# A change to a kernel

A Trainium2 kernel in raw Bass. Each change is traced through the code before it is run; then its result is given, and at the end why.

## The inputs

From the reference program:

~~~python
D_MODEL = 1024
BATCH = 1
SEQ = 512
DEPTH = 2
N_MIXERS = 2
N_CONV = (DEPTH + 1) // 2
N_ATTN = DEPTH // 2
CONV_WIDTH = 31
N_HEADS = 8
HEAD_DIM = D_MODEL // (2 * N_HEADS)
V_DIM = 2 * HEAD_DIM
Q_BLOCK = 128
NUM_BUCKETS = 32
MAX_EXACT = NUM_BUCKETS // 2
MAX_DISTANCE = 128
D_FF = int(math.ceil(8 * D_MODEL / 3 / 256) * 256)
PLE_DIM = 256
EPS = 1e-6
CHUNK = 64
A_HEADS = 8
A_HEAD_DIM = 64
A_WIDTH = A_HEADS * A_HEAD_DIM
IDX_HEADS = 8
IDX_DIM = 64
TOPK_MAX = 256
B_WIDTH = 512
B_GROUPS = 8
SHORT_CONV = 3
C_WIDTH = 512
POOL_WINDOWS = (2, 4, 8, 16)
C_GROUPS = len(POOL_WINDOWS)
C_GROUP_DIM = C_WIDTH // C_GROUPS
D_HEADS = 8
D_NOPE = 64
D_ROPE = 32
D_V = 64
Q_LORA = 384
KV_LORA = 256
ROPE_BASE = 10000.0
D_FF_2 = 2816
FFN_CONV = 3
LN_EPS = 1e-5
RMS_EPS = 1e-6
DN_ALPHA = (2 * DEPTH) ** 0.25
DN_BETA = (8 * DEPTH) ** -0.25
NEG = -1e30
EVEN_IN = sum(EVEN_SIZES)
EVEN_OUT = A_WIDTH + B_WIDTH
ODD_SIZES = (C_WIDTH, Q_LORA, KV_LORA, D_ROPE)
N_ODD = DEPTH // 2
def setup_inputs(seed=0):
    out = dict(first_inputs(seed))
    for name, value in second_inputs(seed + 1).items():
        if name != "x":
            out[name + "_2"] = value
    return out
def setup_inputs(seed=0):
    import zlib
    import numpy as np
    out = dict(_drawn_inputs(seed))
    spreads = {}
    factors = {'attn_lambda_k2': 2.992,
     'ple_norm_g': 3.713,
     'ada_b_2': 3.18,
     'ln_mix_g_2': 3.728,
     'ln_mix_b_2': 3.979,
     'ln_ffn_g_2': 3.982,
     'ln_ffn_b_2': 4.013,
     'q_norm_g_2': 8.0,
     'w_uq_2': 4.317,
     'kv_norm_g_2': 8.0}
    for name, (base, spread) in spreads.items():
        noise = np.random.default_rng([zlib.crc32(name.encode()), seed]).standard_normal(out[name].shape)
        drawn = base * np.exp(spread * noise) if base else spread * noise
        out[name] = __import__('jax').numpy.asarray(drawn.astype(out[name].dtype))
    for name, factor in factors.items():
        out[name] = (out[name] * factor).astype(out[name].dtype)
    return out
~~~

## The kernel

This version passes the check below. Parts that the changes do not touch are left out, as marked.

~~~python
import math
from contextlib import ExitStack
import concourse.bass as bass
import numpy as np
from concourse import mybir
F32 = mybir.dt.float32
F32R = mybir.dt.float32r
ALU = mybir.AluOpType
ACT = mybir.ActivationFunctionType
AX = mybir.AxisListType
P = 128
S = 512
D = 1024
DC = D // P
NB = S // P
FF = 2816
FC = FF // P
HC = FC // 2
CONV = 31
SIDE = 10
PLE = 256
HEADS = 8
LAMBDA_INIT = 0.8 - 0.6 * math.exp(-0.3)
BUCKETS = 32
DN_ALPHA = 4 ** 0.25
EPS_RMS, EPS_LN = 1e-6, 1e-5
NEG = -1e30
TAKEN = -3e38
TOPK = 128
QL, KVL, ROPE, NOPE = 384, 256, 32, 64
QK_DIM = NOPE + ROPE
WINDOWS = (2, 4, 8, 16)
RING = 4
HI_RING = 2
BANKS = 4
SLOT = 2048
PARAM_WIDTHS = [
# ... lines 38 to 48 left out
N_PARAMS = _n
CONST_WIDTHS = [("ident", P), ("flip", P), ("ones", P), ("ones64", P), ("rot", QK_DIM), ("key_rot", QK_DIM), ("key_move", QK_DIM), ("chunkmask", P),
# ... lines 51 to 55 left out
N_CONSTS = _n
LATE_WIDTH = HEADS * P + 2 * S
WIDTHS = {"ple0": 10 * P, "ple1": 10 * P, "e_keyw": DC * 136}
UNSPLIT = ("o_pool", "o_uq", "o_ukv")
# ... lines 60 to 62 left out
    def stage(name, slots, tiles_of_slot, transfers=1):
        nonlocal tiles, splits
        stages[name] = (len(loads), slots, tiles)
        for j in range(slots):
            loads.append(transfers)
            tiles += tiles_of_slot
            tiles_after.append(tiles)
            splits += name not in UNSPLIT
            split_no.append(0 if name in UNSPLIT else splits)
            down = name.startswith("down")
            width.append(HC * P if down else DC * 160 if (name, j) == ("o_in", 4) else WIDTHS.get(name, SLOT))
    def ffn(n):
        for part in "ab":
            stage(f"up{n}{part}", HC, 2, 2)
            stage(f"down{n}{part}", DC, 1)
# ... lines 78 to 106 left out
    def __init__(self, first, counter=None, unroll=0):
        self.first, self.counter, self.unroll = first, counter, unroll
    def at(self, f):
        if self.counter is None:
            return f(self.first)
        return f(self.first) + self.counter * (f(self.first + self.unroll) - f(self.first))
def run_steps(engine, n, body, unroll=4, peel=0, tail=0):
    for j in range(min(peel, n)):
        body(Step(j))
    turns = (n - peel - tail) // unroll
    if turns > 1:
        with engine.Fori(0, turns) as i:
            for s in range(unroll):
                body(Step(peel + s, i, unroll))
    else:
        turns = 0
    for j in range(peel + turns * unroll, n):
        body(Step(j))
class Tally:
    def __init__(self):
        self.seen = {}
    def next(self, sem, n=1):
        self.seen[sem.name] = self.seen.get(sem.name, 0) + n
        return self.seen[sem.name]
    def take(self, sem, n):
        return self.next(sem, n) - n
class Chain:
    def __init__(self, engine, sem):
        self.engine, self.sem = engine, sem
        self.base = self.local = 0
        self.per, self.step_base = 0, 0
    def begin(self, per):
        self.base += self.local
        self.local, self.per = 0, per
    def step(self, st):
        assert self.local in (0, self.per), self.local
        self.local = 0
        self.step_base = st.at(lambda j: j * self.per)
    def end(self, n):
        assert self.local == self.per, self.local
        self.base += n * self.per
        self.local = self.step_base = 0
    def __call__(self, instruction, open_=0):
        instruction.then_inc(self.sem, 1)
        self.local += 1
        self.engine.wait_ge(self.sem, self.base + self.step_base + self.local - open_)
def build(nc, a, out):
    stages, landed_due, tiles_after, split_no, slot_width = plan_slots()
    n_slots = len(slot_width)
    with ExitStack() as ctx:
        place = [-(-nc.sbuf_base // 32) * 32]
        def region(floats, *tensors):
            made = [nc.alloc_sbuf_tensor_at(name, [P, n_], dt, offset=place[0] + 4 * at) for name, at, n_, dt in tensors]
            place[0] += -(-4 * floats // 32) * 32
            return made if len(made) > 1 else made[0]
        def sb(name, width, dt=F32):
            return region(width, (name, 0, width, dt))
        def sem(name):
            return ctx.enter_context(nc.semaphore(name))
# ... lines 166 to 179 left out
        ps = ctx.enter_context(nc.psum_tensor("ps", [P, 8, S], F32))
        bias_rows = nc.dram_tensor("bias_rows", [HEADS, 640], F32).ap()
        def chunk(t, c, n=1):
            return t[:, c * S:(c + n) * S]
        def pcol(name, i=0):
            at = PARAM_AT[name] + i
            return par[:, at:at + 1]
        def pcol_at(name, st, f):
            if st.counter is None:
                return pcol(name, f(st.first))
            return par[:, bass.ds(st.at(lambda j: PARAM_AT[name] + f(j)), 1)]
        def chunk_at(t, st, f):
            if st.counter is None:
                return chunk(t, f(st.first))
            return t[:, bass.ds(st.at(lambda j: f(j) * S), S)]
        def const(name, width=None):
            at = CONST_AT[name]
            return con[:, at:at + (width or dict(CONST_WIDTHS)[name])]
        ident, flip, ones, ones64 = const("ident"), const("flip"), const("ones"), const("ones64")
        rot, chunkmask, negdist = const("rot"), const("chunkmask"), const("negdist")
        key_rot, key_move = const("key_rot"), const("key_move")
        eps_rms, eps_ln = con[:, CONST_AT["eps"]:CONST_AT["eps"] + 1], con[:, CONST_AT["eps"] + 1:CONST_AT["eps"] + 2]
        sq = [chunk(tmp, 0), chunk(tmp, 1)]
        sum1, sum2 = chunk(tmp, 2), chunk(tmp, 3)
        rinv = [chunk(tmp, 4), chunk(tmp, 5)]
        act_tmp = [chunk(tmp, 6), chunk(tmp, 7)]
        ada_acc = arena[:, 0:6 * D]
        ada_slot = [arena[:, (6 + s) * D:(7 + s) * D] for s in range(2)]
        conv_out = arena[:, 0:DC * S]
        WP = sum((b + 1) * P for b in range(NB))
# ... lines 210 to 215 left out
        MAPS = {
# ... lines 217 to 220 left out
        def cut(t, at, n_):
            return t[:, at:at + n_]
        pt_even = [cut(p_sb, 0, 512), cut(p_sb, 512, 384), cut(p_sb, 896, 256), cut(p_sb, 1152, 128)]
        pt_rest = [cut(p_sb, 1280, 384), cut(p_sb, 1664, 256), cut(p_sb, 1920, 128)]
        TURNED = {
# ... lines 226 to 229 left out
        def probs(kind, g, comp, b):
            at = comp * WP + p_off[b]
            return MAPS[kind][g % 2][:, at:at + (b + 1) * P]
        def probs_t(kind, g, kc):
            return TURNED[kind][g % 2][kc]
        PADW = CONV - 1 + S
# ... lines 236 to 240 left out
        E_Q, E_K, E_QI, E_KI, E_CV, E_SC = 0, 4, 8, 12, 13, 17
        e_pad = act[:, 20 * S:20 * S + 2 + S]
        index_w = small[:, 0:32]
        index_raw = rinv[0]
        POOLW = 16 + S
        pool_in = [act[:, 16 * S + g * POOLW:16 * S + (g + 1) * POOLW] for g in range(4)]
# ... lines 247 to 267 left out
        stat_done = sem("stat_done")
# ... lines 269 to 274 left out
        var_done = sem("var_done")
        rinv_done = sem("rinv_done")
        t_ready = sem("t_ready")
        hi_done = sem("hi_done")
# ... lines 279 to 294 left out
        d_chain, a_chain = sem("d_chain"), sem("a_chain")
        qk_normed = sem("qk_normed")
        ln_done = sem("ln_done")
        bias_in = sem("bias_in")
        bias_mm = sem("bias_mm")
# ... lines 300 to 317 left out
        def q_chunk(c):
            return chunk(act, c)
        def head_rows(h_, width):
            return slice(64 * (h_ % 2), 64 * (h_ % 2) + 64)
        def tok(b):
            return slice(b * P, (b + 1) * P)
        ATT = {
# ... lines 325 to 338 left out
            def load(name, sources, unroll=4):
                k0, slots, _ = stages[name]
                def body(st):
                    s = (k0 + st.first) % RING
                    if k0 + st.first >= RING:
                        sp.wait_ge(tile_done, st.at(lambda j: tiles_after[k0 + j - RING]))
                    for dst, src in sources(st, raw[s]):
                        sp.dma_start(dst, src).then_inc(landed[s], 16)
                run_steps(sp, slots, body, unroll, peel=4)
            def columns(w, st, f, width=256):
                w = w.rearrange("(c p) n -> p c n", p=P)
                if st.counter is None:
                    return w[:, :, f(st.first):f(st.first) + width]
                return w[:, :, bass.ds(st.at(f), width)]
            def k_by(slot, kc, width):
                return slot[:, 0:kc * width].rearrange("p (c n) -> p c n", c=kc)
            def plain(w, at=0, kc=DC, width=256):
                return lambda st, slot: [(k_by(slot, kc, width), columns(w, st, lambda j: at + j * width, width))]
            def pair(wa, wb, at_a=0, at_b=0, kb=DC):
                def f(st, slot):
                    return [
                        (k_by(slot[:, 0:DC * P], DC, P), columns(wa, st, lambda j: at_a + j * P, P)),
                        (k_by(slot[:, DC * P:], kb, P), columns(wb, st, lambda j: at_b + j * P, P)),
                    ]
                return f
            def ffn(i, gate, up, dn, at_b=0):
                for z, part in enumerate("ab"):
                    first = z * HC * P
                    load(f"up{i}{part}", pair(gate, up, first, at_b + first))
                    load(f"down{i}{part}", plain(dn[first:first + HC * P], 0, HC, P))
# ... lines 369 to 390 left out
            def key_and_w(st, slot):
                to = slot[:, 0:DC * 136].rearrange("p (c n) -> p c n", c=DC)
                wr = w.rearrange("(c p) n -> p c n", p=P)
                return [(to[:, :, 0:64], wr[:, :, 2048:2112]), (to[:, :, 64:128], wr[:, :, 2048:2112]),
                        (to[:, :, 128:136], wr[:, :, 2112:2120])]
# ... lines 396 to 407 left out
            def odd_in(st, slot):
                width = 256 if st.first < 4 else 160
                return [(k_by(slot, DC, width), w2[:, :, st.first * 256:st.first * 256 + width])]
# ... lines 411 to 421 left out
        def _(pe):
# ... lines 423 to 425 left out
            def slot_of(name, st):
                k0 = stages[name][0]
                k = k0 + st.first
                pe.wait_ge(w_ready, st.at(lambda j: split_no[k0 + j]))
                return w_hi[k % HI_RING], w_lo[k % RING]
            def raw_slot(name, j=0):
                k = stages[name][0] + j
                pe.wait_ge(landed[k % RING], landed_due[k])
                return raw[k % RING]
            def open_tile(t0, st, per, i):
                t = lambda j: t0 + per * j + i
                pe.wait_ge(tile_used, st.at(lambda j: t(j) + 1))
                return ps[:, t(st.first) % BANKS]
            def product(bank, w, x, start, stop):
                pe.matmul(bank, w[0], x[0], start=start, stop=False)
                pe.matmul(bank, w[0], x[1], start=False, stop=False)
                return pe.matmul(bank, w[1], x[0], start=False, stop=stop)
            def halves(pair_, f):
                return f(pair_[0]), f(pair_[1])
            def xu(k):
                return chunk(u_hi, k), chunk(u_lo, k)
            def plain_cols(w, i, k):
                return halves(w, lambda t: t[:, k * 256 + i * P:k * 256 + (i + 1) * P])
            def pair_cols(w, i, k):
                return halves(w, lambda t: t[:, i * DC * P + k * P:i * DC * P + (k + 1) * P])
            PLAIN = ("pw2", "qk", "wo", "e_index", "e_qk", "e_gate", "e_out", "o_in", "o_out")
# ... lines 452 to 454 left out
                def body(st):
                    w = slot_of(name, st)
                    for i in range(2):
                        bank = open_tile(t0, st, 2, i)
                        for k in range(kc[i]):
                            mm = product(bank, cols(w, i, k), x[i](k), k == 0, k == kc[i] - 1)
                        mm.then_inc(tile_done, 1)
                    if behind:
                        behind(st.first)
# ... lines 464 to 479 left out
            def rest(name, body, count):
                turns = count // 4
                if turns > 1:
                    with pe.Fori(0, turns) as i:
                        for s in range(4):
                            body(Step(1 + s, i, 4))
                else:
                    turns = 0
                for j in range(1 + 4 * turns, 1 + count):
                    body(Step(j))
# ... lines 490 to 492 left out
                def body(st):
                    w = slot_of(name, st)
                    bank = open_tile(t0, st, 1, 0)
                    for k in range(HC):
                        if k in (0, HC - 1):
                            pe.wait_ge(x_ready, x0 + (HC - 1 if k == 0 else HC))
                        mm = product(bank, halves(w, lambda t: t[:, k * P:(k + 1) * P]),
                                     (chunk(act_hi, k), chunk(act_lo, k)), k == 0, k == HC - 1)
                    mm.then_inc(tile_done, 1)
                run_steps(pe, DC, body, 4)
            def rms_stat(adds=9):
                n.take(squared, DC)
                pe.wait_ge(summed, n.next(summed, adds))
                pe.matmul(ps[:, 4], ones, sum2, start=True, stop=True).then_inc(stat_done, 1)
            def ln_stat():
                n.take(squared, DC)
                pe.wait_ge(summed, n.next(summed, 18))
                pe.matmul(ps[:, 4], ones, sum1, start=True, stop=True).then_inc(stat_done, 1)
                pe.matmul(ps[:, 5], ones, sum2, start=True, stop=True).then_inc(stat_done, 1)
            def mod_vector(half):
                if half == 0:
                    pe.wait_ge(ada_summed, n.next(ada_summed))
                for c in range(24 * half, 24 * half + 24):
                    mm = pe.matmul(ps[:, 6, c:c + 1], ada_acc[:, c * P:(c + 1) * P], ones[:, 0:1], start=True, stop=True)
                if half:
                    mm.then_inc(mod_done, 1)
            def values(name):
                t0 = stages[name][2]
                def body(st):
                    w = slot_of(name, st)
                    for i in range(2):
                        bank = open_tile(t0, st, 2, i)
                        for b in range(2):
                            for k in range(DC):
                                mm = product(bank[:, b * 256:(b + 1) * 256],
                                             halves(xu(k), lambda t: t[:, tok(2 * i + b)]),
                                             halves(w, lambda t: t[:, k * 256:(k + 1) * 256]), k == 0, k == DC - 1)
                        mm.then_inc(tile_done, 1)
                run_steps(pe, stages[name][1], body, 4)
            def attention(kind):
                spec = ATT[kind]
                G, C = spec["heads"], spec["comps"]
# ... lines 535 to 591 left out
                def stat(g):
                    pe.wait_ge(squared, n.next(squared))
                    if g > 0:
                        pe.wait_ge(ln_done, n.next(ln_done))
                    pe.matmul(ps[:, 3], ones, sq[g % 2], start=True, stop=True).then_inc(stat_done, 1)
                turned_at = 2 * HEADS * {"diff": 0, "dsa": 1, "mla": 2}[kind]
# ... lines 598 to 610 left out
                if spec["norm"]:
                    n.next(ln_done)
            pe.wait_ge(bias_in, n.next(bias_in))
            pe.matmul(ps[0:HEADS, 6], v_sb[0:BUCKETS + 1, 0:HEADS], v_sb[0:BUCKETS + 1, 8:520], start=True, stop=True)
# ... lines 615 to 621 left out
            for i in range(2):
# ... lines 623 to 635 left out
                def head_sums(j):
                    for t in (2 * j, 2 * j + 1):
                        pe.wait_ge(squared, n.next(squared))
                        if t >= 2:
                            pe.wait_ge(ln_done, n.next(ln_done))
                        pe.matmul(ps[:, 4 + t % 2], ones64, sq[t % 2], start=True, stop=True).then_inc(stat_done, 1)
                stage_gemm("qk", behind=lambda j: head_sums(j - 1) if j >= 1 else None)
                head_sums(7)
                n.next(ln_done, 2)
                values("v")
                pe.wait_ge(qk_normed, 16)
# ... lines 647 to 757 left out
        def _(dve):
# ... lines 759 to 761 left out
            def read_tile(st, f):
                dve.wait_ge(tile_done, st.at(lambda j: f(j) + 1))
                return ps[:, f(st.first) % BANKS]
            def one_tile(t):
                return read_tile(Step(0), lambda _: t)
            def sums_begin(ln):
                dve.memset(sum2, 0.0).then_inc(summed, 1)
                if ln:
                    dve.memset(sum1, 0.0).then_inc(summed, 1)
                return n.take(summed, 18 if ln else 9), n.take(squared, DC)
            def sums_add(st, base, src, ln):
                s0, q0 = base
                if ln:
                    dve.wait_ge(summed, st.at(lambda j: s0 + 2 + 2 * j))
                    dve.tensor_tensor(sum1, sum1, src, ALU.add).then_inc(summed, 1)
                dve.wait_ge(squared, st.at(lambda j: q0 + j + 1))
                if not ln:
                    dve.wait_ge(summed, st.at(lambda j: s0 + 1 + j))
                dve.tensor_tensor(sum2, sum2, sq[st.first % 2], ALU.add).then_inc(summed, 1)
            def low(t, hi, lo, count):
                dve.wait_ge(hi_done, count)
                dve.tensor_tensor(lo, t, hi.bitcast(F32), ALU.subtract).then_inc(x_ready, 1)
            def low_u(c, count, t=None):
                low(sq[c % 2] if t is None else t, chunk(u_hi, c), chunk(u_lo, c), count)
            def rms_apply(gain, gain_at):
                i0, x0 = n.take(hi_done, DC), n.take(x_ready, DC)
                n.take(t_ready, DC)
                dve.wait_ge(rinv_done, n.next(rinv_done))
                for c in range(DC + 1):
                    if c < DC:
                        if c >= 2 or x0:
                            dve.wait_ge(x_ready, x0 + max(c - 1, 0))
                        dve.scalar_tensor_tensor(sq[c % 2], chunk(h, c), pcol(gain, gain_at + c), rinv[0],
                                                 ALU.mult, ALU.mult).then_inc(t_ready, 1)
                    if c >= 1:
                        low_u(c - 1, i0 + c)
            def ln_apply(src, gain, gain_at, last=False):
# ... lines 799 to 801 left out
                dve.wait_ge(mean_done, n.next(mean_done))
                link(dve.tensor_tensor(rinv[1], mean, mean, ALU.mult))
                link(dve.scalar_tensor_tensor(var, ps[:, 5], 1.0 / D, rinv[1], ALU.mult, ALU.subtract))
                link(dve.tensor_scalar(var, var, 0.0, None, ALU.max))
                dve.sem_inc(var_done, 1)
                dve.wait_ge(rinv_done, n.next(rinv_done))
                for c in range(DC + 1):
                    if c < DC:
# ... lines 810 to 815 left out
                        link(dve.tensor_tensor(t, chunk(src, c), mean, ALU.subtract))
                        dve.scalar_tensor_tensor(t, t, pcol(gain, gain_at + c), rinv[0],
                                                 ALU.mult, ALU.mult).then_inc(xn_ready, 1)
                    if c >= 1 and not last:
                        low_u(c - 1, i0 + c)
            def residual(name, bias=None, gate=None, first=True, sums=True):
                t0 = stages[name][2]
                ln = gate is not None
                base = sums_begin(ln) if sums else None
                link.begin(1 if ln and first else 0)
                def body(st):
                    link.step(st)
                    bank = read_tile(st, lambda j: t0 + j)
                    hc = chunk_at(h, st, lambda j: j)
                    if ln:
                        g = mod[:, gate + st.first:gate + st.first + 1] if st.counter is None else \
                            mod[:, bass.ds(st.at(lambda j: gate + j), 1)]
                        if first:
                            t = act_tmp[st.first % 2]
                            link(dve.tensor_scalar(t, bank, g, None, ALU.mult))
                            dve.scalar_tensor_tensor(hc, hc, DN_ALPHA, t, ALU.mult, ALU.add).then_inc(tile_used, 1)
                        else:
                            dve.scalar_tensor_tensor(hc, bank, g, hc, ALU.mult, ALU.add).then_inc(tile_used, 1)
                        if sums:
                            dve.wait_ge(tile_used, st.at(lambda j: BANKS + t0 + j + 1))
                    elif bias is not None:
                        dve.scalar_tensor_tensor(hc, bank, pcol_at(bias, st, lambda j: j), hc,
                                                 ALU.add, ALU.add).then_inc(tile_used, 1)
                    else:
                        dve.tensor_tensor(hc, bank, hc, ALU.add).then_inc(tile_used, 1)
                    if sums:
                        sums_add(st, base, hc, ln)
                run_steps(dve, DC, body, 4)
                link.end(DC)
# ... lines 850 to 869 left out
                def body(st):
                    link.step(st)
                    bank = read_tile(st, lambda j: t0 + 2 * j + 1)
                    dve.wait_ge(act_done, st.at(lambda j: a0 + j + 1))
                    t = sq[st.first % 2]
                    dve.wait_ge(x_ready, st.at(lambda j: x0 + j))
                    dve.tensor_tensor(t, act_tmp[st.first % 2], bank, ALU.mult).then_inc(t_ready, 1)
                    dve.wait_ge(t_ready, st.at(lambda j: y0 + j + 1))
                    dve.sem_inc(tile_used, 2)
                    low(t, chunk_at(act_hi, st, lambda j: j), chunk_at(act_lo, st, lambda j: j), st.at(lambda j: i0 + j + 1))
                    ada_step(i, st, jj)
# ... lines 881 to 888 left out
            def up_conv_stage(i, layer, part):
# ... lines 890 to 893 left out
                def body(st):
                    link.step(st)
                    par_ = st.first % 2
                    tiles = [(act_tmp[par_], z), (rinv[par_], FC + z)]
                    banks = [read_tile(st, lambda j: t0 + 2 * j), read_tile(st, lambda j: t0 + 2 * j + 1)]
                    dve.wait_ge(act_done, st.at(lambda j: a0 + 3 * j + 2))
# ... lines 900 to 907 left out
                    dve.wait_ge(x_ready, st.at(lambda j: x0 + j))
                    dve.tensor_tensor(sq[par_], act_tmp[par_], rinv[par_], ALU.mult).then_inc(t_ready, 1)
                    low(sq[par_], chunk_at(act_hi, st, lambda j: j), chunk_at(act_lo, st, lambda j: j), st.at(lambda j: i0 + j + 1))
                link.begin(4)
# ... lines 912 to 919 left out
                def body(st):
                    link.step(st)
                    bank = read_tile(st, lambda j: t0 + 2 * j + 1)
                    dve.wait_ge(act_done, st.at(lambda j: a0 + j + 1))
                    t = act_tmp[st.first % 2]
                    link(dve.tensor_tensor(t, t, bank, ALU.mult))
                    hc = chunk_at(h, st, lambda j: j)
                    dve.tensor_tensor(hc, hc, t, ALU.add).then_inc(tile_used, 2)
                    if sums:
                        sums_add(st, base, hc, False)
                run_steps(dve, DC, body, 4)
                link.end(DC)
            def mod_stage(layer):
                link.begin(0)
                dve.wait_ge(mod_done, n.next(mod_done))
                m = mod[:, layer * 48:(layer + 1) * 48]
                at = PARAM_AT["ada_b"] + layer * 48
                link(dve.tensor_tensor(m, ps[:, 6, 0:48], par[:, at:at + 48], ALU.add))
                link(dve.tensor_scalar(m[:, 8:24], m[:, 8:24], 1.0, None, ALU.add))
                link(dve.tensor_scalar(m[:, 32:48], m[:, 32:48], 1.0, None, ALU.add))
                dve.sem_inc(mod_ready, 1)
            def attention(kind):
# ... lines 942 to 949 left out
                def reciprocals(g):
                    dve.wait_ge(exp_done, e0 + (g + 1) * 4 * C)
                    if g > 0:
                        dve.wait_ge(scaled, s0 + 4 * g)
                    if C == 2:
                        if g > 0:
                            dve.wait_ge(mixed, 4 * g)
                        link(dve.reciprocal(rowinv[:, 4:8], rowsum[:, 4:8]))
                        link(dve.tensor_scalar(rowinv[:, 4:8], rowinv[:, 4:8], lam[:, 6:7], None, ALU.mult))
                    dve.reciprocal(rowinv[:, 0:4], rowsum[:, 0:4]).then_inc(inv_done, 1)
                def mix(g):
                    for b in range(NB):
                        dve.wait_ge(scaled, s0 + 4 * g + b + 1)
                        dve.scalar_tensor_tensor(probs(kind, g, 0, b), probs(kind, g, 1, b), rowinv[:, 4 + b:5 + b],
                                                 probs(kind, g, 0, b), ALU.mult, ALU.add).then_inc(mixed, 1)
                for g in range(G + 4 if norm else G + 3):
# ... lines 966 to 1002 left out
                    if norm and 0 <= g - 3 < G:
                        dve.wait_ge(rinv_done, n.next(rinv_done))
                        o = act_tmp[(g - 3) % 2]
                        dve.scalar_tensor_tensor(o, o, lam[:, 7:8], rinv[(g - 3) % 2], ALU.mult, ALU.mult).then_inc(t_ready, 1)
            dve.wait_ge(inputs_landed, 64)
            dve.memset(v_sb[BUCKETS:BUCKETS + 1, 0:HEADS], NEG).then_inc(bias_in, 1)
# ... lines 1009 to 1057 left out
            ln_apply(conv_out, "conv_ln_g", 0)
            residual("pw2", bias="conv_b_pw2")
            for i in range(2):
                rms_apply("ffn_norm_g", i * DC)
# ... lines 1062 to 1076 left out
                for j in range(9):
# ... lines 1078 to 1080 left out
                    if j >= 1:
                        for t in (2 * j - 2, 2 * j - 1):
                            dve.wait_ge(rinv_done, n.next(rinv_done))
                            dve.scalar_tensor_tensor(chunk(act, t), chunk(act, t), pcol("q_norm_g" if t < 8 else "k_norm_g"),
                                                     rinv[t % 2], ALU.mult, ALU.mult).then_inc(qk_normed, 1)
                t0 = stages["v"][2]
                vv = v_sb[:].rearrange("p (b n) -> p b n", b=NB)
# ... lines 1088 to 1126 left out
            def topk_rounds(count):
                for _ in range(min(count, len(rounds))):
                    b, r = rounds.pop(0)
                    nk = (b + 1) * P
                    sc = scores[b][:, 0:nk]
                    link(dve.max(best, sc))
                    link(dve.match_replace(sc, best, sc, TAKEN))
                    if r == TOPK // 8 - 1:
                        m = masks[:, b * S:b * S + nk]
                        link(dve.tensor_scalar(m, sc, TAKEN, 1.0, ALU.is_equal, ALU.subtract))
                        link(dve.tensor_scalar(m, m, -NEG, None, ALU.mult))
                        link(dve.tensor_tensor(m[:, nk - P:nk], m[:, nk - P:nk], chunkmask, ALU.add))
# ... lines 1139 to 1199 left out
            for i in range(5):
                if i in (0, 3):
                    dve.wait_ge(rinv_done, n.next(rinv_done))
                dve.scalar_tensor_tensor(lat[i], lat[i], pcol("lat_g", i), rinv[0 if i < 3 else 1],
                                         ALU.mult, ALU.mult).then_inc(lat_ready, 1)
            sums_of = [tmp[:, 2 * S:2 * S + POOLW], tmp[:, 6 * S:6 * S + POOLW]]
# ... lines 1206 to 1274 left out
            def low_halves(name, first, last):
                k0 = stages[name][0]
                def body(st):
                    j = first + st.first
                    at = lambda x: k0 + first + x
                    r, width = (k0 + j) % RING, slot_width[k0 + j]
                    pool.wait_ge(w_rounded, st.at(lambda x: split_no[at(x)]))
                    pool.tensor_tensor(w_lo[r][:, 0:width], raw[r][:, 0:width], w_hi[(k0 + j) % HI_RING][:, 0:width].bitcast(F32),
                                       ALU.subtract).then_inc(w_ready, 1)
                run_steps(pool, last - first, body, 4, tail=1 if name == "o_in" else 0)
            def normalise(kind):
                for g in range(HEADS):
                    inverses[0] += 1
                    pool.wait_ge(inv_done, inverses[0])
                    for b in range(NB):
                        m = probs(kind, g, 0, b)
                        pool.tensor_scalar(m, m, rowinv[:, b:b + 1], None, ALU.mult).then_inc(scaled, 1)
            def side_sums(c):
                acc = side_acc[c % 2]
                for i in range(1, SIDE):
                    m = c * (SIDE - 1) + i - 1
                    pool.wait_ge(side_ready, c * SIDE + i + 1)
                    if m:
                        pool.wait_ge(side_added, m)
                    pool.tensor_tensor(acc, acc, side_prod[m % 3], ALU.add).then_inc(side_added, 1)
            low_halves("pw1", 0, 2)
            for c in range(DC):
                if c < DC - 2:
                    low_halves("pw1", c + 2, c + 3)
                else:
                    low_halves("pw2", c + 2 - DC, c + 3 - DC)
                side_sums(c)
            low_halves("pw2", 2, 4)
            for name, (_, slots, _) in stages.items():
                if name in UNSPLIT or name in ("pw1", "pw2"):
                    continue
                if name in ("wo", "e_out", "o_out"):
                    low_halves(name, 0, 2)
                    normalise({"wo": "diff", "e_out": "dsa", "o_out": "mla"}[name])
                    low_halves(name, 2, slots)
                else:
                    low_halves(name, 0, slots)
        @block.scalar
        def _(sc):
            n = Tally()
            link = Chain(sc, a_chain)
            def tile_ready(st, f):
                sc.wait_ge(tile_done, st.at(lambda j: f(j) + 1))
                return ps[:, f(st.first) % BANKS]
            def squares(wait, src, ln, loop=True):
                s0 = n.take(summed, 18 if ln else 9)
                def body(st):
                    wait(st)
                    if loop or st.first >= 2:
                        sc.wait_ge(summed, st.at(lambda j: s0 + (2 * j if ln else j)))
                    sc.activation(sq[st.first % 2], chunk_at(src, st, lambda j: j), ACT.Square).then_inc(squared, 1)
                if loop:
                    run_steps(sc, DC, body, 4)
                else:
                    for c in range(DC):
                        body(Step(c))
            def split(k):
                st, f = (Step(0), lambda _: k) if isinstance(k, int) else k
                slot = f(st.first)
                if slot >= n_slots or split_no[slot] == 0:
                    return
                if slot >= HI_RING:
                    sc.wait_ge(tile_done, st.at(lambda j: tiles_after[f(j) - HI_RING]))
                sc.wait_ge(landed[slot % RING], st.at(lambda j: landed_due[f(j)]))
                width = slot_width[slot]
                sc.activation(w_hi[slot % HI_RING][:, 0:width], raw[slot % RING][:, 0:width], ACT.Copy).then_inc(w_rounded, 1)
            def split_after(name, st):
                k0 = stages[name][0]
                split((st, lambda j: k0 + j + HI_RING))
            def high(dst, src):
                sc.activation(dst, src, ACT.Copy).then_inc(hi_done, 1)
            def residual(name, ln, per=2):
                t0 = stages[name][2]
                def wait(st):
                    if st.first >= per and st.first % per == 0:
                        split_after(name, Step(st.first // per - 1))
                    sc.wait_ge(tile_used, BANKS + t0 + st.first + 1)
                squares(wait, h, ln, loop=False)
                split_after(name, Step(DC // per - 1))
            def splits(name):
                for j in range(stages[name][1]):
                    split_after(name, Step(j))
            def inverse_root(src, scale, eps, to, done=rinv_done, mark=None):
                link(sc.activation(to, src, ACT.Ln, bias=eps, scale=scale))
                if mark is not None:
                    sc.sem_inc(mark, 1)
                sc.activation(to, to, ACT.Exp, scale=-0.5).then_inc(done, 1)
            def rms():
                link.begin(0)
                sc.wait_ge(stat_done, n.next(stat_done))
                inverse_root(ps[:, 4], 1.0 / D, eps_rms, rinv[0])
                n.take(x_ready, DC)
                for c in range(DC):
                    sc.wait_ge(t_ready, n.next(t_ready))
                    high(chunk(u_hi, c), sq[c % 2])
            def ln(eps, finish, last=False):
                link.begin(0)
                sc.wait_ge(stat_done, n.next(stat_done, 2))
                sc.activation(sum1, ps[:, 4], ACT.Copy, scale=1.0 / D).then_inc(mean_done, 1)
                sc.wait_ge(var_done, n.next(var_done))
                inverse_root(sum2, 1.0, eps, rinv[0])
                for c in range(DC):
                    sc.wait_ge(xn_ready, n.next(xn_ready))
                    finish(c, act_tmp[c % 2])
            def operand(c, src, func, bias, scale=1.0):
                if c >= 2:
                    sc.wait_ge(x_ready, n.seen.get(x_ready.name, 0) - 1)
                n.next(x_ready)
                sc.activation(sq[c % 2], src, func, bias=bias, scale=scale)
                sc.activation(chunk(u_hi, c), src, func, bias=bias, scale=scale).then_inc(hi_done, 1)
            def to_mixer(c, sh, scl):
                operand(c, chunk(h, c), ACT.Identity, mod[:, sh + c:sh + c + 1], mod[:, scl + c:scl + c + 1])
            def dn_finish(shift_name, at, sh, scl):
                def f(c, xn):
                    hc = chunk(h, c)
                    if sh is None:
                        sc.activation(hc, xn, ACT.Identity, bias=pcol(shift_name, at + c)).then_inc(h_out, 1)
                    else:
                        link(sc.activation(hc, xn, ACT.Identity, bias=pcol(shift_name, at + c)))
                        to_mixer(c, sh, scl)
                return f
            def gates(name, func, which, biased=False):
                t0 = stages[name][2]
                def body(st):
                    bank = tile_ready(st, lambda j: t0 + 2 * j + which)
                    sc.wait_ge(tile_used, st.at(lambda j: BANKS + t0 + 2 * j - 2))
                    bias = pcol_at("conv_b_pw1", st, lambda j: DC + j) if biased else con[:, CONST_AT["zero"]:CONST_AT["zero"] + 1]
                    sc.activation(act_tmp[st.first % 2], bank, func, bias=bias).then_inc(act_done, 1)
                return body
            def ada_load(layer, st, jj):
                first = jj(st.first)
                s_ = first % 4
                for kk in range(2):
                    if first >= 1:
                        sc.wait_ge(ada_used, st.at(lambda j: 2 * (layer * 24 + jj(j) - 1) + kk + 1))
                    at = st.at(lambda j: (jj(j) - s_) // 4 * D)
                    cols = slice(at, at + D) if st.counter is None else bass.ds(at, D)
                    rows = a["ada_w"][layer][(2 * s_ + kk) * P:(2 * s_ + kk + 1) * P]
                    sc.dma_start(ada_slot[kk], rows[:, cols]).then_inc(ada_landed[kk], 16)
            def swiglu(i, part):
# ... lines 1420 to 1424 left out
                def body(st):
                    gate(st)
                    split_after(name, st)
                    sc.wait_ge(t_ready, st.at(lambda j: y0 + j + 1))
                    high(chunk_at(act_hi, st, lambda j: j), sq[st.first % 2])
                    ada_load(i, st, jj)
# ... lines 1431 to 1433 left out
            def conv_taps(i, layer, part):
                name = f"up{i}{part}"
                t0 = stages[name][2]
                y0 = n.take(t_ready, HC)
                n.take(x_ready, HC)
                h0 = n.take(h_ready, HC)
                z = 0 if part == "a" else HC
                sc.wait_ge(tile_used, BANKS + t0)
                def body(st):
                    for k, (y, at) in enumerate([(act_tmp[st.first % 2], z), (rinv[st.first % 2], FC + z)]):
                        bank = tile_ready(st, lambda j: t0 + 2 * j + k)
                        tap = pcol_at("ffn_conv_w", st, lambda j: layer * 132 + (at + j) * 3 + 2)
                        sc.activation(y, bank, ACT.Copy, scale=tap).then_inc(act_done, 1)
                    split_after(name, st)
                    sc.wait_ge(h_ready, st.at(lambda j: h0 + j + 1))
                    y = rinv[st.first % 2]
                    sc.activation(y, y, ACT.Silu).then_inc(act_done, 1)
                    sc.wait_ge(t_ready, st.at(lambda j: y0 + j + 1))
                    high(chunk_at(act_hi, st, lambda j: j), sq[st.first % 2])
                run_steps(sc, HC, body, 4, tail=2)
            def attention(kind):
                link.begin(0)
                G, C, norm = ATT[kind]["heads"], ATT[kind]["comps"], ATT[kind]["norm"]
                t0, o0 = n.take(turned, 4 * G), n.take(o_done, G)
                st0 = n.take(stat_done, G if norm else 0)
                y0 = n.take(t_ready, G if norm else 0)
                n.take(x_ready, G if norm else G // 2)
                out0 = 4 if kind == "mla" else 0
                for g in range(G + 4 if norm else G + 3):
                    if g < G:
                        if inverses[0] > 0:
                            sc.wait_ge(inv_done, inverses[0])
                        if g >= 2:
                            sc.wait_ge(turned, t0 + 4 * (g - 1))
                        inverses[0] += 1
                        for i in range(4 * C):
                            comp, b = i // 4, i % 4
                            sc.wait_ge(max_done, n.next(max_done))
                            sc.activation(probs(kind, g, comp, b), ps[:, 4 + items[0] % 4, 0:(b + 1) * P], ACT.Exp,
                                          bias=nmax[:, i:i + 1], accum_out=rowsum[:, i:i + 1]).then_inc(exp_done, 1)
                            items[0] += 1
                    if 0 <= g - 1 < G:
                        for kc in (1, 2):
                            sc.wait_ge(turned, t0 + 4 * (g - 1) + kc + 1)
                            if g - 1 >= 2:
                                sc.wait_ge(o_done, o0 + g - 2)
                            sc.activation(probs_t(kind, g - 1, kc), ps[:, kc % 2, 0:(NB - kc) * P], ACT.Copy).then_inc(turned_act, 1)
                    if norm and 0 <= g - 4 < G:
                        sc.wait_ge(t_ready, y0 + g - 3)
                        high(chunk(u_hi, g - 4), act_tmp[g % 2])
                    if norm and 0 <= g - 2 < G:
                        sc.wait_ge(o_copied, n.next(o_copied))
                        if g - 2 >= 2:
                            sc.wait_ge(stat_done, st0 + g - 3)
                        sc.activation(sq[g % 2], act_tmp[g % 2], ACT.Square).then_inc(squared, 1)
                    if not norm and g % 2 == 1 and g >= 3:
                        sc.wait_ge(o_copied, n.next(o_copied))
                        high(chunk(u_hi, out0 + (g - 3) // 2), act_tmp[(g - 3) // 2 % 2])
                    if norm and 0 <= g - 3 < G:
                        sc.wait_ge(stat_done, st0 + g - 2)
                        if g - 3 >= 2:
                            sc.wait_ge(t_ready, y0 + g - 4)
                        inverse_root(ps[:, 3], 1.0 / P, eps_rms, rinv[(g - 3) % 2], mark=ln_done)
            items, inverses = [0], [0]
            sc.wait_ge(inputs_landed, 64)
            sc.activation(cond, par[:, PARAM_AT["c"]:PARAM_AT["c"] + DC], ACT.Silu).then_inc(cond_ready, 1)
            sc.wait_ge(lam_mm, 1)
            sc.activation(lam[:, 2:4], ps[:, 5, 0:2], ACT.Exp).then_inc(lam_exp, 1)
            sc.wait_ge(x_landed, 16 * DC)
            squares(lambda st: None, h, False, loop=False)
            split(0)
            split(1)
            rms()
            sigmoid = gates("pw1", ACT.Sigmoid, 1, biased=True)
            s0 = n.take(summed, 18)
            for c in range(DC + 1):
                if c < DC:
                    sigmoid(Step(c))
                    split_after("pw1", Step(c))
                if c >= 1:
                    sc.wait_ge(h_ready, n.next(h_ready))
                    sc.wait_ge(summed, s0 + 2 * (c - 1))
                    sc.activation(sq[(c - 1) % 2], chunk(conv_out, c - 1), ACT.Square).then_inc(squared, 1)
                if c < DC:
                    sc.wait_ge(conv_in_ready, c + 1)
                    for i in range(SIDE):
                        t = CONV - SIDE + i
                        m = c * (SIDE - 1) + i - 1
                        if i == 0:
                            to = side_acc[c % 2]
                            if c >= 2:
                                sc.wait_ge(side_used, c - 1)
                        else:
                            to = side_prod[m % 3]
                            if m >= 3:
                                sc.wait_ge(side_added, m - 2)
                        sc.activation(to, conv_in[c % 2][:, t:t + S], ACT.Copy, scale=pcol("conv_dw_w", c * CONV + t)).then_inc(side_ready, 1)
            ln(eps_rms, lambda c, xn: operand(c, xn, ACT.Silu, pcol("conv_ln_b", c)))
            residual("pw2", False)
            for i in range(2):
                rms()
                ada_load(i, Step(0), lambda j: j)
                swiglu(i, "a")
                splits(f"down{i}a")
                swiglu(i, "b")
                residual(f"down{i}b", False, 1)
                sc.wait_ge(p_landed, 16 * (i + 1))
                sc.activation(p_hi[:], p_sb[:, 0:2 * S], ACT.Copy).then_inc(p_rounded, 1)
                rms()
                gate = gates(f"ple{i}", ACT.Sigmoid, 0)
                t0 = stages[f"ple{i}"][2]
                if i == 1:
                    for j in range(DC):
                        gate(Step(j))
                        split_after("ple1", Step(j))
                    break
                s0 = n.take(summed, 9)
                for c in range(DC + 1):
                    if c < DC:
                        gate(Step(c))
                        split_after("ple0", Step(c))
                    if c >= 1:
                        sc.wait_ge(tile_used, BANKS + t0 + 2 * c)
                        sc.wait_ge(summed, s0 + c - 1)
                        sc.activation(sq[(c - 1) % 2], chunk(h, c - 1), ACT.Square).then_inc(squared, 1)
                rms()
                link.begin(0)
                t0 = stages["qk"][2]
                st0 = n.take(stat_done, 16)
                for j in range(9):
                    if j < 8:
                        for t in (2 * j, 2 * j + 1):
                            sc.wait_ge(tile_used, BANKS + t0 + t + 1)
                            if t >= 2:
                                sc.wait_ge(stat_done, st0 + t - 1)
                            sc.activation(sq[t % 2], chunk(act, t), ACT.Square).then_inc(squared, 1)
                        split_after("qk", Step(j))
                    if j >= 1:
                        for t in (2 * j - 2, 2 * j - 1):
                            sc.wait_ge(stat_done, st0 + t + 1)
                            if t >= 2:
                                sc.wait_ge(qk_normed, t - 1)
                            inverse_root(ps[:, 4 + t % 2], 1.0 / 64, eps_rms, rinv[t % 2], mark=ln_done)
                splits("v")
                attention("diff")
                residual("wo", False)
            link.begin(0)
            sc.wait_ge(mod_ready, 1)
            sc.wait_ge(tile_used, BANKS + stages["e_index"][2])
            for c in range(DC):
                to_mixer(c, 0, 8)
            splits("e_index")
            splits("e_keyw")
            for i in range(3 * HEADS):
                nk = (i // HEADS + 2) * P
                sc.wait_ge(scores_ready, 4 * 2 * HEADS + i + 1)
                if i >= 2:
                    sc.wait_ge(relu_used, i - 1)
                sc.activation(act_tmp[i % 2][:, 0:nk], ps[:, 4 + i % 4, 0:nk], ACT.Relu).then_inc(relu_done, 1)
            splits("e_qk")
            splits("e_v")
            sc.wait_ge(relu_used, 3 * HEADS)
            t0 = stages["e_conv"][2]
            for j in range(4):
                bank = tile_ready(Step(0), lambda _: t0 + 2 * j)
                sc.wait_ge(tile_used, BANKS + t0 + 2 * j - 2)
                sc.activation(act_tmp[j % 2], bank, ACT.Copy).then_inc(act_done, 1)
                split_after("e_conv", Step(j))
            splits("e_gate")
            sc.wait_ge(tile_done, stages["e_out"][2])
            n.take(x_ready, 4)
            for t in range(4):
                sc.wait_ge(t_ready, n.next(t_ready))
                high(chunk(u_hi, 4 + t), chunk(act, E_CV + t))
            attention("dsa")
            residual("e_out", True)
            ln(eps_ln, dn_finish("ln_mix_b", 0, 24, 32))
            conv_taps(2, 0, "a")
            splits("down2a")
            conv_taps(2, 0, "b")
            residual("down2b", True, 1)
            ln(eps_ln, dn_finish("ln_ffn_b", 0, 48, 48 + 8))
            link.begin(0)
            splits("o_in")
            t0 = stages["o_in"][2]
            st0 = n.take(stat_done, 5)
            for i in range(5):
                sc.wait_ge(tile_used, BANKS + t0 + 4 + i + 1)
                if i >= 2:
                    sc.wait_ge(stat_done, st0 + i - 1)
                sc.activation(sq[i % 2], lat[i], ACT.Square).then_inc(squared, 1)
                if i == 2:
                    sc.wait_ge(stat_done, st0 + 3)
                    inverse_root(ps[:, 4], 1.0 / QL, eps_rms, rinv[0])
            sc.wait_ge(stat_done, st0 + 5)
            inverse_root(ps[:, 5], 1.0 / KVL, eps_rms, rinv[1])
            n.take(x_ready, 4)
            for g in range(4):
                sc.wait_ge(t_ready, n.next(t_ready))
                high(chunk(u_hi, g), sq[g % 2])
            splits("o_pool")
            splits("o_uq")
            splits("o_ukv")
            attention("mla")
            residual("o_out", True)
            ln(eps_ln, dn_finish("ln_mix_b", DC, 48 + 24, 48 + 32))
            conv_taps(3, 1, "a")
            splits("down3a")
            conv_taps(3, 1, "b")
            residual("down3b", True, 1)
            ln(eps_ln, dn_finish("ln_ffn_b", DC, None, None))
def constant_arrays():
# ... lines 1646 to 1666 left out
    table = lambda f: np.tile(np.tile(f(ang).T.astype(np.float32), (2, 1)), (4, 1))
# ... lines 1668 to 1676 left out
def kernel(**inputs):
# ... lines 1678 to 1680 left out
    def feature_columns(v):
        return np.reshape(v, (-1, P)).T
    def taps_last(w):
        return np.reshape(w, (w.shape[0], -1, P)).transpose(2, 1, 0).reshape(P, -1)
    def twice(v):
        return np.concatenate([v.reshape(-1), v.reshape(-1)])[:, None]
# ... lines 1687 to 1720 left out
    for name, v in arrays.items():
        feeds[f"in_{name}"] = np.ascontiguousarray(v)
        aps[name] = nc.dram_tensor(f"in_{name}", v.shape, F32, kind="ExternalInput").ap()
    out = nc.dram_tensor("out_t", (D, S), F32, kind="ExternalOutput").ap()
# ... lines 1725 to 1728 left out
~~~

## The check

Each version is built for the chip and then run in the instruction-level simulator with its race detector on. The run must end, and the outputs must be finite and agree with the reference within bounds. A version can fail by a data race, a semaphore race, a deadlock, NaN or inf, wrong values, a read of memory that it has not written, or a refusal by the build. The simulator fills memory that was never written with NaN and refuses most reads of bytes that still belong to an earlier tile. The race detector takes semaphore waits and drains, with what follows from them, as order. Queue order serves between TensorE's matmuls and transposes, except in the row-tile case below; on another engine it does not order a compute instruction's write after an earlier compute instruction's read, whatever the distance. It also counts as data races, when nothing orders them, two engines on one PSUM bank and 32-partition quadrant, reads included; two matmuls from different row tiles of one tiling mode into one bank and quadrant; and two Pool instructions in which different Q7 cores both read or both write the same 16 partitions, the cores being counted from each operand's start partition. A wait on an engine's compute instruction covers its earlier compute instructions. Most reads of SBUF or PSUM bytes last written under another tensor's name are refused, padding included.

## Change 1, to the kernel above

~~~diff
--- before.py
+++ after.py
@@ -1348,7 +1348,10 @@
                 split((st, lambda j: k0 + j + HI_RING))
             def high(dst, src):
                 sc.activation(dst, src, ACT.Copy).then_inc(hi_done, 1)
+            def ln_table_ahead():
+                sc.preload_act_table_set("natural_log")
             def residual(name, ln, per=2):
+                ln_table_ahead()
                 t0 = stages[name][2]
                 def wait(st):
                     if st.first >= per and st.first % per == 0:
@@ -1499,6 +1502,7 @@
             sc.activation(cond, par[:, PARAM_AT["c"]:PARAM_AT["c"] + DC], ACT.Silu).then_inc(cond_ready, 1)
             sc.wait_ge(lam_mm, 1)
             sc.activation(lam[:, 2:4], ps[:, 5, 0:2], ACT.Exp).then_inc(lam_exp, 1)
+            ln_table_ahead()
             sc.wait_ge(x_landed, 16 * DC)
             squares(lambda st: None, h, False, loop=False)
             split(0)
@@ -1509,6 +1513,8 @@
             for c in range(DC + 1):
                 if c < DC:
                     sigmoid(Step(c))
+                    if c == DC - 1:
+                        ln_table_ahead()
                     split_after("pw1", Step(c))
                 if c >= 1:
                     sc.wait_ge(h_ready, n.next(h_ready))
@@ -1551,6 +1557,8 @@
                 for c in range(DC + 1):
                     if c < DC:
                         gate(Step(c))
+                        if c == DC - 1:
+                            ln_table_ahead()
                         split_after("ple0", Step(c))
                     if c >= 1:
                         sc.wait_ge(tile_used, BANKS + t0 + 2 * c)
@@ -1569,11 +1577,15 @@
                             sc.activation(sq[t % 2], chunk(act, t), ACT.Square).then_inc(squared, 1)
                         split_after("qk", Step(j))
                     if j >= 1:
-                        for t in (2 * j - 2, 2 * j - 1):
+                        pair_ = (2 * j - 2, 2 * j - 1)
+                        for t in pair_:
                             sc.wait_ge(stat_done, st0 + t + 1)
                             if t >= 2:
                                 sc.wait_ge(qk_normed, t - 1)
-                            inverse_root(ps[:, 4 + t % 2], 1.0 / 64, eps_rms, rinv[t % 2], mark=ln_done)
+                            link(sc.activation(rinv[t % 2], ps[:, 4 + t % 2], ACT.Ln, bias=eps_rms, scale=1.0 / 64))
+                            sc.sem_inc(ln_done, 1)
+                        for t in pair_:
+                            sc.activation(rinv[t % 2], rinv[t % 2], ACT.Exp, scale=-0.5).then_inc(rinv_done, 1)
                 splits("v")
                 attention("diff")
                 residual("wo", False)
~~~

### Trace

1. Hunks in order.
 - New `ln_table_ahead()`, one call `sc.preload_act_table_set("natural_log")`: no tensor operand, no `then_inc`, no wait.
 - `residual` on scalar calls it first: "pw2", "down0b", "down1b", "wo", "e_out", "down2b", "o_out", "down3b".
 - One call after the `lam_exp` Exp.
 - One call after the last pw1 sigmoid (c = 7), before `split_after`.
 - One call after the last ple0 gate (c = 7).
 - The qk loop: `inverse_root` per tile becomes two Lns, then two Exps. It touches `rinv[0]`, `rinv[1]`, PSUM banks 4 and 5, `stat_done`, `qk_normed`, `ln_done`, `rinv_done`, `a_chain`.

2. Names. `ln_table_ahead` is defined before `residual` in the same scalar function and closes over `sc`. The parameter `ln` of `residual` does not hide it. `pair_` is new in the scalar function; the PE's `pair_` is a parameter elsewhere. `eps_rms`, `link` and `rinv` are in scope. Python raises nothing here.

3. What does the preload do to data? The Trainium skill's page on ScalarE activation LUTs says a table load copies a backing slot into the active tables, and warns that a function missing from the active set gives a smooth wrong result, which is normally prevented by a back-end pass that puts a load before each activation needing one. So could a preload leave a later function without its set?
 - After `lam_exp`: squares, Copy splits, then `rms()` with Ln. Square and Copy are cheap functions; the page lists copy as filler in every set, and gives square a 1-ULP budget among such functions.
 - After sigmoid c = 7: Copy split, Square, Copy taps with scale, then `ln(...)`: Copy, Ln, Exp, Silu.
 - In `residual`: Square and Copy, then `rms()` or `ln(...)`, whose first table function is Ln.
 - After gate c = 7 of ple0: Copy, Square, then Ln.
 Exp after Ln needed its own provision before the change too, since Ln, Exp, Sigmoid and Silu were already mixed. The preload alters only which set is active at the start of each stretch, and the next demanding function is Ln in every case.

4. Is the call accepted by the builder? The printed lines do not define `preload_act_table_set`, and the skill names `natural_log_exp_and_others` but no set called exactly `natural_log`. This cannot be settled from the code. It stays a residual risk and no finding. The call has no memory operand, so no partition, dtype or space rule bears on it, and all uses are outside `Fori`: `residual` squares run with `loop=False`, and the pw1 and ple0 loops are Python ranges.

5. Does the load disturb a semaphore count? It carries no increment. In `residual("wo")` it follows the attention's last instructions, whose increments stay attached to themselves. Every later wait keeps its constant.

6. Now the qk loop. Scalar, j = 0: squares of t = 0, 1 and a split. j = 1: squares t = 2, 3 wait `stat_done` st0+1 and st0+2; pair (0, 1): Ln 0 waits st0+1, Ln 1 waits st0+2, then Exp 0, Exp 1. Can PE give st0+2 before any Ln? `head_sums(0)` handles t = 0, 1 with only `squared` waits, so yes.

7. j = 2: squares t = 4, 5 wait st0+3 and st0+4. PE `head_sums(1)`: t = 2 waits the first `ln_done`, t = 3 the second; both were raised in scalar j = 1. Pair (2, 3): Ln 2 waits `qk_normed` 1, Ln 3 waits `qk_normed` 2. Vector normalises tile 0 after the first `rinv_done` and tile 1 after the second; both Exps were issued in scalar j = 1. A cycle would need Ln 3 to wait on tile 2's normalising, but it waits for tile 1 (t - 1 = 2 counts tiles 0 and 1). None exists.

8. Middle, j = 5: pair (8, 9). Ln 8 waits st0+9 and `qk_normed` 7 (tiles 0 to 6); Ln 9 waits st0+10 and `qk_normed` 8 (tiles 0 to 7). Exps 6 and 7 came in j = 4. Last, j = 8: pair (14, 15) waits st0+15, st0+16, `qk_normed` 13 and 14; `head_sums(7)` waits for Ln 12 and Ln 13, issued in j = 7. Sixteen `ln_done` increments meet 14 waits plus `n.next(ln_done, 2)`. Sixteen `rinv_done` increments remain.

9. Could vector's own loop hold this up? Tile reading in its j is partly left out (1078 to 1080); the printed part normalises 2j-2 and 2j-1 in order. Scalar's squares at j need `tile_used` from vector's j, reached after vector's j-1 normalising, which needs Exps of scalar's j-1. Those are already issued. Closed for the printed lines.

10. Read-after-write on `rinv`. `link(...)` attaches `a_chain` to each Ln and waits with `open_=0`, so Ln t has completed before `ln_done` rises and before its Exp. ScalarE's write is therefore visible to the in-place Exp. Chain counts: one `link` per tile as in `inverse_root`, with `link.begin(0)` above and no `step`, so `self.local` runs 1 to 16 unchanged.

11. Write-after-read on `rinv[0]`: Ln 2 overwrites what vector read for tile 0; `sc.wait_ge(qk_normed, t - 1)` orders it, and vector's read followed Exp 0 through `rinv_done`. For `rinv[1]`, Ln 3 waits count 2. The Exp in the later loop follows the same Ln. For Ln 1 no `qk_normed` wait exists, but it reaches `stat_done` st0+2, which lies behind qk products that needed the rms operands; earlier use of `rinv` is behind those. Its only lost predecessor is Exp 0, which writes the other half.

12. PSUM banks. Ln 0 reads bank 4, Ln 1 bank 5. PE writes bank 4 for t = 2 only after `ln_done` 1, raised after the chain wait on Ln 0; bank 5 for t = 3 after `ln_done` 2. While Ln 1 reads bank 5, PE may write bank 4: different banks, no conflict. Exps touch SBUF only.

13. Is `rinv_done` ambiguous now that two Exps stand back to back without a wait? Vector's wait for base+1 could only be met early by Exp 1 if it finished before Exp 0. The Trainium skill's PSUM page calls ScalarE's queue strict FIFO, and the check counts a wait on one instruction as covering earlier ones. Both increments come from one engine, so the first count means Exp 0. The values computed are the same: scale 1/64, `eps_rms`, Exp at -0.5.

14. Forecast: no fault was found on the printed lines. The riskiest new access is Ln 2j-1 overwriting `rinv[1]` ahead of Exp 2j-2, closed by `sc.wait_ge(qk_normed, t - 1)`. What remains is the unseen builder call with its set name. The version is expected to pass.

Verdict before the run: it passes the check (chance of passing: 88 in 100).

### Result

The version passed the check. It also gave the right result on a Trainium2 chip.

## Why change 1 passed

A near version failed with a data race:

~~~text
PsumBankConflict: PSUM bank conflict (core 0): PE WRITE(ps) and the earlier Activation READ(ps) both use PSUM bank 4, partitions 0-31, and nothing orders them: the earlier instruction is Activation instruction #357 and engine PE is only synchronized with Activation instructions through #354.
Prior Instruction I-19121 : ACT Activation wait:S[stat_done]>=7 out=[dt.float32@tmp_66_set+2048:[[4096, 128], [1, 512]]] in=[dt.float32@ps_set+2048:[[4096, 128], [1, 512]], dt.float32@con_68_set+1504:[[1507, 128], [1, 1]], 0.015625, 0] func=ActivationFunctionType.Ln  update:S[a_chain]++1
[cut]
~~~

From that version to this one:

~~~diff
--- before.py
+++ after.py
@@ -1583,5 +1583,5 @@
                             if t >= 2:
                                 sc.wait_ge(qk_normed, t - 1)
-                            link(sc.activation(rinv[t % 2], ps[:, 4 + t % 2], ACT.Ln, bias=eps_rms, scale=1.0 / 64), 1 if t % 2 == 0 else 0)
+                            link(sc.activation(rinv[t % 2], ps[:, 4 + t % 2], ACT.Ln, bias=eps_rms, scale=1.0 / 64))
                             sc.sem_inc(ln_done, 1)
                         for t in pair_:
~~~

The easiest place to break is the early release of the PSUM bank in the qk loop. `sc.sem_inc(ln_done, 1)` is not attached to the Ln, so it is sound only because `link(sc.activation(rinv[t % 2], ps[:, 4 + t % 2], ACT.Ln, ...))` keeps `open_=0`. Chain then waits for `self.base + self.step_base + self.local`, which includes that Ln.

The near version passed 1 for even t. Its wait stopped one increment short, and `ln_done` could rise while the Ln still read bank 4. PE's `pe.wait_ge(ln_done, n.next(ln_done))` then ordered nothing against that read.

The message agrees: an Ln with scale 0.015625 (1/64), bank 4, and PE "only synchronized with Activation instructions through #354", short of #357. Counting the `stat_done` increments that the printed scalar code waits for gives six before this loop, so `wait:S[stat_done]>=7` is tile 0. The PE write is likely the statistic for tile 2, since the message does not name it.

The deciding rule, that one engine's write and another's read of a PSUM bank and quadrant need an order, stands in the message and in the Trainium skill's PSUM page. The near version on a chip: not run.

The grouped Exps add no cycle: Ln t waits for `qk_normed` t - 1, whose Exps belong to the previous pair.

The trace in hindsight. The forecast was right. Steps 10 and 12 decided it: the default `open_=0` completes each Ln before `ln_done`, and PE writes bank 4 for tile 2 only after the first `ln_done`. Steps 7 and 8 recount correctly, the last pair's waits of 13 and 14 included.

Step 14 ranked the overwrite of `rinv[1]` as riskiest, while the near version broke at the bank read that step 12 had closed.

Step 4's doubt about `preload_act_table_set("natural_log")` rested on unseen builder code; the build settles that it is accepted, and the right chip result removes the wrong-table doubt of step 3 for this kernel. Step 9 leaned on partly left-out vector lines, and the pass settles that no deadlock follows.

To carry over. When a loop that frees a PSUM bank through a separate `sem_inc` is regrouped, check that the wait in front of that increment covers the very instruction that reads the bank, and that no grouped wait needs a result that its own engine issues only behind that wait.
